# A change to a kernel

A Trainium2 kernel in raw Bass. Each change is traced through the code before it is run; then its result is given, and at the end why.

## The inputs

From the reference program:

~~~python
D_MODEL = 1024
BATCH = 1
SEQ = 256
DEPTH = 2
GRID_W = 64
CTX_LEN = 256
D_MIX = D_MODEL
CONF_W = D_MIX // 4
SCONV_W = D_MIX // 4
LRU_W = D_MIX // 2
MIX_HEAD_DIM = 64
MIX_HEADS = D_MIX // MIX_HEAD_DIM
CONF_K = 31
SCONV_K = 3
LRU_CONV_K = 4
CONF_PAD = ((CONF_K - 1) // 2, (CONF_K - 1) // 2)
SCONV_PAD = ((SCONV_K - 1) // 2, (SCONV_K - 1) // 2)
LRU_PAD = (LRU_CONV_K // 2, LRU_CONV_K - 1 - LRU_CONV_K // 2)
LRU_HEAD_DIM = 64
LRU_HEADS = LRU_W // LRU_HEAD_DIM
LRU_C = 8.0
D_FF = ((8 * D_MODEL // 3 + 127) // 128) * 128
N_EXPERTS = 8
TOP_K = 2
N_DENSE = (DEPTH + 1) // 2
N_MOE = DEPTH // 2
EPS = 1e-6
SPLITS = (CONF_W, 2 * CONF_W, 2 * CONF_W + SCONV_W, 2 * CONF_W + 2 * SCONV_W,
          2 * CONF_W + 3 * SCONV_W, 2 * CONF_W + 3 * SCONV_W + LRU_W)
W_IN_COLS = 2 * CONF_W + 3 * SCONV_W + 2 * LRU_W
C_X_START = SPLITS[4]
C_X_END = SPLITS[5]
kernel_name = 'hybrid_conformer_shortconv_rglru_moe_dit'
~~~

The reference program's inputs, by name, type and shape:

~~~text
x: float32 [1, 256, 1024]
c: float32 [1, 1024]
ctx: float32 [1, 256, 1024]
c_ctx: float32 [1024]
w_mod: float32 [2, 1024, 6144]
b_mod: float32 [2, 6144]
g_norm1: float32 [2, 1024]
g_norm2: float32 [2, 1024]
w_in: float32 [2, 1024, 2304]
conf_w: float32 [2, 31, 256]
conf_b: float32 [2, 256]
conf_ln_g: float32 [2, 256]
conf_ln_b: float32 [2, 256]
sconv_w: float32 [2, 3, 256]
lru_conv_w: float32 [2, 4, 512]
lru_conv_b: float32 [2, 512]
lru_wa: float32 [2, 2, 8, 64, 64]
lru_ba: float32 [2, 2, 512]
lru_wx: float32 [2, 2, 8, 64, 64]
lru_bx: float32 [2, 2, 512]
lru_lam: float32 [2, 2, 512]
g_mix: float32 [2, 1024]
w_out: float32 [2, 1024, 1024]
ffn_w1: float32 [1, 1024, 2816]
ffn_w3: float32 [1, 1024, 2816]
ffn_w2: float32 [1, 2816, 1024]
router_w: float32 [1, 1024, 8]
router_b: float32 [1, 8]
moe_w1: float32 [1, 8, 1024, 2816]
moe_w3: float32 [1, 8, 1024, 2816]
moe_w2: float32 [1, 8, 2816, 1024]
g_final: float32 [1024]
~~~

## The kernel

This version passes the check below. Parts that the changes do not touch are left out, as marked.

~~~python
import concourse.bass as bass
from concourse import mybir
from contextlib import ExitStack
F32 = mybir.dt.float32
F32R = mybir.dt.float32r
I32 = mybir.dt.int32
U32 = mybir.dt.uint32
ALU = mybir.AluOpType
ACT = mybir.ActivationFunctionType
AXX = mybir.AxisListType.X
P = 128
D = 1024
KD = D // P
NC = 256
NX = 256
T = NC + NX
GRID = 64
ROWS = NX // GRID
DFF = 2816
KF = DFF // P
KG = KF // 2
NE = 8
CAP = 128
# ... lines 24 to 29 left out
CW = 2048
RAW = 5
SPL = 3
WIN_ORDER = [0, 1, 4, 3, 2, 5, 6, 7, 8]
NWIN, NWOUT = 9, 4
UP, DOWN = 2 * KF // 2, KF // 2
PER_EXPERT = UP + DOWN
NORM1 = 8
GROUPS = 4
# ... lines 39 to 45 stand in the diff
    for name, rows in parts:
        COL[name] = row
        out.append((name, row, rows))
        row += rows
    return out, row
TABLES, COLS = [], 0
for _n, _parts in enumerate([
# ... lines 53 to 93 left out
POS = {c: n for n, c in enumerate(CHUNKS)}
def width(c):
    return KG * P if c[0] == "down" else CW
def program(nc, a, out, known, marks):
    def at(*name):
        return known[name] if known else 1
    ctx = ExitStack()
    with ctx:
        def sem(name):
            return ctx.enter_context(nc.semaphore(name))
        cursor = [-(-nc.sbuf_base // 64) * 64]
        def sb(name, shape, dt=F32):
            size = 4
            for s in shape[1:]:
                size *= s
            t = nc.alloc_sbuf_tensor_at(name, shape, dt, offset=cursor[0])
            cursor[0] += -(-size // 32) * 32
            return t
        ident = sb("ident", [P, P])
        ones_d = sb("ones_d", [P, P])
        ones_h = sb("ones_h", [P, KD, HEADS])
        eps = sb("eps", [P, 1])
# ... lines 116 to 118 left out
        modT = sb("modT", [P, 2, 48, 2])
# ... lines 120 to 124 left out
        xT = sb("xT", [P, KD, T])
        raw = sb("raw", [P, RAW, CW])
        w_hi = sb("w_hi", [P, SPL, CW], F32R)
        w_lo = sb("w_lo", [P, SPL, CW], F32R)
# ... lines 129 to 132 left out
        rs = sb("rs", [P, T])
# ... lines 134 to 148 left out
        la = sb("la", [P, 4, T])
        lm = sb("lm", [P, 4, T])
# ... lines 151 to 153 left out
        f_hi = sb("f_hi", [P, KG, T], F32R)
        f_lo = sb("f_lo", [P, KG, T], F32R)
        cursor[0] = area
        hT = sb("hT", [P, KD, NX])
        ht_hi = sb("ht_hi", [P, 2, D], F32R)
        ht_lo = sb("ht_lo", [P, 2, D], F32R)
        sel = sb("sel", [P, 2, CAP], F32R)
# ... lines 161 to 168 stand in the diff
        y_lo = sb("y_lo", [P, D], F32R)
        rw = sb("rw", [P, KD, NE])
        rb = sb("rb", [1, NE])
        iota_e = sb("iota_e", [P, NE])
        lg = sb("lg", [P, 2, NE])
        top = sb("top", [P, 2, 8])
        topi = sb("topi", [P, 2, 8], U32)
# ... lines 176 to 182 left out
        cw1 = sb("cw1", [P, 2, 1])
        warm = sb("warm", [P, 1])
        slot_w = sb("slot_w", [P, 1])
# ... lines 186 to 192 left out
        before = sb("before", [P, P])
# ... lines 194 to 196 left out
        fq = sb("fq", [P, KD, NX])
        fy = sb("fy", [P, KD, NX])
        fo = sb("fo", [P, 2, D])
        bank = [ctx.enter_context(nc.psum_tensor(f"bank{i}", [P, 512], F32)) for i in range(8)]
        MOD, STAT = bank[6], bank[7]
        pe_done, act_done, dve_done, pool_done = sem("pe_done"), sem("act_done"), sem("dve_done"), sem("pool_done")
        table_in, gate_in, rout_in, stored = sem("table_in"), sem("gate_in"), sem("rout_in"), sem("stored")
        raw_in = [sem(f"raw_in{s}") for s in range(RAW)]
        exp_in = [sem(f"exp_in{s}") for s in range(RAW)]
        fin_dve, fin_act, fin_pe = sem("fin_dve"), sem("fin_act"), sem("fin_pe")
        arrived, level = {}, [0] * RAW
        for n, c in enumerate(CHUNKS):
            level[n % RAW] += 32 if c[0] == "up" else 16
# ... lines 210 to 216 stand in the diff
                return ("xt", KD - 1)
            return ("lo", ORD[c]) if c in ORD else ("used",) + c
        def free_sem(c):
            return dve_done if c in ORD else pe_done
        lo = [0, NC]
        streams = [(0, 1), (1,)]
        def tok(s):
            return slice(s * NC, (s + 1) * NC)
        def colv(name, i, n=1):
            return PT[:, COL[name] + i:COL[name] + i + n]
        def vp_x(t, k):
            v = vp[:, t, NC + 2 * CONF_PAD:].rearrange("p (r w) -> p r w", r=ROWS)
# ... lines 229 to 242 left out
            if c[0] == "w_out":
                return a["w_out"][l].rearrange("(k p) c -> p k c", p=P)[:, :, 256 * c[2]:256 * c[2] + 256]
            if c[0] == "down":
                w = a["ffn_w2"][0].rearrange("(k p) c -> p k c", p=P)
                return w[:, KG * l:KG * l + KG, P * c[2]:P * c[2] + P]
            return (a["ctx"] if l == 0 else a["x"])[0].rearrange("(t p) c -> p t c", p=P)
# ... lines 249 to 254 stand in the diff
            return STAT[:, 0:256] if j % 2 else MOD[:, 256:512]
        def evacuated(c):
            if c[0] == "w_in" and c[2] != 3:
                return act_done, at("evac", ORD[c])
            if c[0] == "w_in":
                return dve_done, at("evac", ORD[c])
            if c[0] == "w_out":
                return dve_done, at("xT", "w_out", c[1], 2 * c[2] + 1)
            if c[0] == "up":
                return dve_done, at("hid", c[1], c[2])
            return dve_done, at("xT", "down", c[1], c[2])
        def y_low(i8, l, ts, dve, V):
            dve.wait_ge(act_done, at("y_hi", l, i8))
            V.scalar_tensor_tensor(h_lo[:, i8, ts], y[:, i8, ts], colv("g_mix", 8 * l + i8),
                                   h_hi[:, i8, ts].bitcast(F32), ALU.mult, ALU.subtract)\
                .then_inc(dve_done, dve_n("y_lo", l, i8))
        block = ctx.enter_context(nc.Block())
        @block.sync
        def _(sp):
            def load(c):
                n = POS[c]
                slot = raw[:, n % RAW, :]
                if n >= RAW:
                    sp.wait_ge(free_sem(CHUNKS[n - RAW]), at(*free_name(CHUNKS[n - RAW])))
                if c[0] == "up":
                    dst = slot.rearrange("p (k w c) -> p k w c", k=KD, w=2)
                    f = P * (KG * c[1] + c[2])
                    for w, name in enumerate(("ffn_w1", "ffn_w3")):
                        src = a[name][0].rearrange("(k p) c -> p k c", p=P)[:, :, f:f + P]
                        sp.dma_start(dst[:, :, w, :], src).then_inc(raw_in[n % RAW], 16)
                else:
                    k = {"x": 2, "down": KG}.get(c[0], KD)
                    dst = slot[:, 0:width(c)].rearrange("p (k c) -> p k c", k=k)
                    sp.dma_start(dst, weights(c)).then_inc(raw_in[n % RAW], 16)
            def gate_weights(l):
                for w, name in enumerate(("lru_wa", "lru_wx")):
                    for d in range(2):
                        src = a[name][l, d].rearrange("(t u) i j -> u i t j", u=2)
                        for u in range(2):
                            half = slice(64 * u, 64 * u + 64)
                            sp.dma_start(G[half, 8 * d + 4 * w:8 * d + 4 * w + 4, half], src[u])\
                              .then_inc(gate_in, 16)
            for n, (parts, _, _) in enumerate(TABLES):
                for name, row, rows in parts:
                    src = a[name]
                    dims = " ".join(f"a{i}" for i in range(len(src.shape)))
                    flat = src.rearrange(f"{dims} -> ({dims})") if len(src.shape) > 1 else src
                    sp.dma_start(rows_sb[row:row + rows, n, :], flat.rearrange("(r c) -> r c", c=P))\
# ... lines 303 to 305 left out
            sp.wait_ge(pool_done, at("G_zero"))
            gate_weights(0)
            for c in CHUNKS[2 + NORM1:]:
                if c == ("up", 0, 5):
                    sp.wait_ge(pe_done, at("gate", 0, 7))
                    gate_weights(1)
                load(c)
# ... lines 313 to 325 stand in the diff
                    sp.dma_start(slot.rearrange("p (k c) -> p k c", k=2), src.rearrange("k p c -> p k c"))\
                      .then_inc(exp_in[E_SLOT[j]], 16)
            K = at("per_expert", "dve")
            last = {E_SLOT[j]: j for j in range(PER_EXPERT)}
            def slot_free(j, shift):
                before = max([i for i in range(j) if E_SLOT[i] == E_SLOT[j]], default=None)
                if before is None:
                    sp.wait_ge(dve_done, at("e_lo", last[E_SLOT[j]]) - K + shift)
                elif before < SPL:
                    sp.wait_ge(dve_done, at("next_lo", before) - K + shift)
                else:
                    sp.wait_ge(dve_done, at("e_lo", before) + shift)
# ... lines 338 to 341 left out
            for c in CHUNKS[-RAW:]:
                sp.wait_ge(free_sem(c), at(*free_name(c)))
            sp.wait_ge(pe_done, at("mm", ORD[("w_out", 1, NWOUT - 1)]))
            sp.dma_start(rw[:, :, :], a["router_w"][0].rearrange("(k p) e -> p k e", p=P)).then_inc(rout_in, 16)
            sp.dma_start(rb[:, :], a["router_b"]).then_inc(rout_in, 16)
            for j in range(RAW):
                expert_chunk(0, j)
            sp.wait_ge(dve_done, at("first_lo", SPL - 1))
# ... lines 350 to 353 left out
            sp.wait_ge(dve_done, at("again"))
# ... lines 355 to 368 left out
        def _(pool):
            def own():
                if pool_n.n:
                    pool.wait_ge(pool_done, pool_n.n)
# ... lines 373 to 389 left out
            for h in range(2):
                own()
                nc.gpsimd.memset(flat[64 * h:64 * h + 64, h:h + (HEADS + 2) * (KD - 1) + 1:HEADS + 2], 1.0 / 64)\
                    .then_inc(pool_done, pool_n())
            own()
            nc.gpsimd.memset(G[:, :, :], 0.0).then_inc(pool_done, pool_n("G_zero"))
            for l in range(2):
                pool.wait_ge(pe_done, at("tables") if l == 0 else at("mm", ORD[("down", 1, KD - 1)]))
                own()
                nc.gpsimd.memset(vp[:, :, :], 0.0).then_inc(pool_done, pool_n())
                own()
                nc.gpsimd.memset(sp_[:, :, :], 0.0).then_inc(pool_done, pool_n())
                own()
                nc.gpsimd.memset(cxp[:, :, :, :], 0.0).then_inc(pool_done, pool_n("padded", l))
                pool.wait_ge(dve_done, at("sx_read", l))
                own()
                nc.gpsimd.memset(spread[:, :, :], 0.0).then_inc(pool_done, pool_n())
                own()
                view = spread[:, :, :].rearrange("q k (h c) -> q k h c", h=2)
                nc.gpsimd.affine_select(out=view, in_=view, compare_op=ALU.not_equal, fill=1.0, base=0,
                                        pattern=[[-2, KD], [-1, 2], [0, 64]], channel_multiplier=1)\
                    .then_inc(pool_done, pool_n("spread", l))
            pool.wait_ge(pe_done, at("mm", ORD[("w_out", 1, NWOUT - 1)]))
            own()
            nc.gpsimd.memset(one[:, :], 1.0).then_inc(pool_done, pool_n())
            own()
            nc.gpsimd.memset(all1[:, :], 1.0).then_inc(pool_done, pool_n())
            own()
            nc.gpsimd.memset(before[:, :], 1.0).then_inc(pool_done, pool_n())
            own()
            nc.gpsimd.iota(iota_s[:, :], pattern=[[1, CAP]], base=0, channel_multiplier=0,
                           allow_small_or_imprecise_dtypes=True).then_inc(pool_done, pool_n())
            own()
            nc.gpsimd.iota(iota_e[:, :], pattern=[[1, NE]], base=0, channel_multiplier=0,
                           allow_small_or_imprecise_dtypes=True).then_inc(pool_done, pool_n())
# ... lines 425 to 430 stand in the diff
                return nc.tensor.matmul(dst, lhsT, rhs, start=first, stop=last)
            def split_mm(dst, w, x, first, last):
                mm(dst, w[0], x[0], first, False)
                mm(dst, w[0], x[1], False, False)
                return mm(dst, w[1], x[0], False, last)
            pe.wait_ge(table_in, 16 * sum(len(parts) for parts, _, _ in TABLES))
            pe.wait_ge(pool_done, at("ident"))
            for n, (_, rows, _) in enumerate(TABLES):
                i = nc.tensor.transpose(STAT[:, P * n:P * n + rows], rows_sb[0:rows, n, :], ident[0:rows, 0:rows])
            i.then_inc(pe_done, pe_n("tables"))
            for s in range(2):
                pe.wait_ge(raw_in[s], 16)
            for d in range(KD):
                if d >= 6:
                    pe.wait_ge(dve_done, at("xT", "in", d - 6))
# ... lines 446 to 449 left out
                i.then_inc(pe_done, pe_n("xt", d))
            rows_left = []
            def columns():
                while rows_left:
                    l, j = rows_left.pop(0)
                    pe.wait_ge(dve_done, at("mod_row", l, j))
                    if (l, j) == (0, 0):
                        pe.wait_ge(pool_done, at("fold"))
# ... lines 458 to 460 left out
                    i.then_inc(pe_done, pe_n("mod_col", l, j))
            def modulation(l, j):
                c = ("mod", l, j)
                slot = POS[c] % RAW
# ... lines 465 to 502 left out
            for l in range(2):
# ... lines 504 to 560 left out
                for g in range(2):
                    for i11 in range(KG):
# ... lines 563 to 571 left out
                        i.then_inc(pe_done, pe_n("mm", ORD[c]))
                        modulations(c)
                    for d in range(KD):
# ... lines 575 to 581 left out
                        i.then_inc(pe_done, pe_n("mm", ORD[c]))
                        modulations(c)
            pe.wait_ge(rout_in, 32)
            pe.wait_ge(pool_done, at("routing"))
# ... lines 586 to 590 left out
            i.then_inc(pe_done, pe_n("logits"))
            pe.wait_ge(*evacuated(("w_out", 1, NWOUT - 1)))
            for t in range(2):
                for k in range(KD):
                    i = nc.tensor.transpose(bank[2 * t + k // 4][:, P * (k % 4):P * (k % 4) + P],
                                            hT[:, k, P * t:P * t + P], ident[:, :])
                i.then_inc(pe_done, pe_n("ht", t))
            pe.wait_ge(dve_done, at("mask"))
            mm(MOD[:, RANK:RANK + NE], before[:, :], mask[:, 0, :], True, True)
            mm(MOD[:, RANK + NE:RANK + 2 * NE], all1[:, :], mask[:, 0, :], True, False)
            mm(MOD[:, RANK + NE:RANK + 2 * NE], before[:, :], mask[:, 1, :], False, True)
            for t in range(2):
# ... lines 603 to 653 stand in the diff
                            cols = slice(D * kk + 512 * half, D * kk + 512 * half + 512)
# ... lines 655 to 678 stand in the diff
            marks[("per_expert", "pe")] = pe_n.n - n0
            pe_n.n, pe_n.again = n0, True
            pe.wait_ge(dve_done, at("again"))
            with pe.Fori(0, MORE, 1) as r:
                left = pe.value_load(again_i[0:1, 0, bass.ds(r, 1)], min_val=0, max_val=NE)
# ... lines 684 to 692 stand in the diff
                    pe.wait_ge(fin_dve, at("fin_y", d))
                    i = nc.tensor.transpose(bank[2 * t + d // 4][:, P * (d % 4):P * (d % 4) + P],
                                            fy[:, d, P * t:P * t + P], ident[:, :])
                i.then_inc(fin_pe, fpe_n("fin_turn", t))
        @block.scalar
        def _(act):
            def hi(s):
# ... lines 700 to 704 left out
                if s >= SPL:
                    act.wait_ge(pe_done, at("mm", s - SPL))
                nc.scalar.activation(w_hi[:, s % SPL, 0:n], raw[:, POS[c] % RAW, 0:n], ACT.Copy)\
                    .then_inc(act_done, act_n("hi", s))
            def squares(l, w, ts, ready):
                for d in range(KD):
                    act.wait_ge(dve_done, at("xT", *ready, d))
                    if d >= 2:
                        act.wait_ge(pe_done, at("ms", l, w, d - 2))
                    nc.scalar.activation(sq[:, d % 2, ts], xT[:, d, ts], ACT.Square)\
                        .then_inc(act_done, act_n("sq", l, w, d))
                act.wait_ge(pe_done, at("ms", l, w, KD - 1))
                nc.scalar.activation(rs[:, ts], STAT[:, ts], ACT.Sqrt, bias=eps[:, :])\
                    .then_inc(act_done, act_n("sd", l, w))
            def h_high(l, w, which, dst, name):
                for d in range(KD):
                    act.wait_ge(dve_done, at("t", l, w, d))
                    for s in which:
                        shift = modT[:, l, 8 * (0 if w == 1 else 3) + d, s:s + 1]
# ... lines 724 to 735 left out
            for l in range(2):
# ... lines 737 to 770 left out
                def gates(d, t):
# ... lines 772 to 778 left out
                    nc.scalar.activation(lr[:, t, :], b[0][:, :], ACT.Tanh, scale=0.5,
                                         bias=colv("lru_ba", 8 * l + q)).then_inc(act_done, act_n())
                    nc.scalar.activation(li[:, t, :], b[1][:, :], ACT.Tanh, scale=0.5,
                                         bias=colv("lru_bx", 8 * l + q)).then_inc(act_done, act_n("gate_read", l, q))
                    act.wait_ge(act_done, act_n.n - 1)
                    k = 8 * l + q
                    nc.scalar.activation(la[:, t, :], lr[:, t, :], ACT.Exp, scale=cln[:, k:k + 1],
                                         bias=cln[:, k:k + 1]).then_inc(act_done, act_n())
                    nc.scalar.activation(lr[:, t, :], lr[:, t, :], ACT.Tanh, scale=clp[:, k:k + 1],
                                         bias=clp[:, k:k + 1]).then_inc(act_done, act_n())
# ... lines 789 to 806 left out
                for t in range(2):
                    act.wait_ge(dve_done, at("conf_n", l, t))
                    nc.scalar.activation(y[:, t, ts], y[:, t, ts], ACT.Silu, scale=colv("conf_ln_g", 2 * l + t),
                                         bias=colv("conf_ln_b", 2 * l + t)).then_inc(act_done, act_n("conf_y", l, t))
# ... lines 811 to 834 left out
                for g in range(2):
                    for i11 in range(KG):
                        s = ORD[("up", g, i11)]
                        act.wait_ge(pe_done, at("mm", s))
                        if i11 >= 2:
                            act.wait_ge(dve_done, at("hid", g, i11 - 2))
                        nc.scalar.activation(tb[:, i11 % 2, :], bank[2 * (s % 3)][:, :], ACT.Silu)\
                            .then_inc(act_done, act_n("silu", g, i11))
                        act.wait_ge(dve_done, at("hid", g, i11))
                        nc.scalar.activation(f_hi[:, i11, :], sq[:, i11 % 2, :], ACT.Copy)\
                            .then_inc(act_done, act_n("f_hi", g, i11))
                        hi(s + SPL)
                    for d in range(KD):
                        s = ORD[("down", g, d)]
                        act.wait_ge(pe_done, at("mm", s))
                        hi(s + SPL)
            h_high(1, 2, (1,), hT, "h")
            for t in range(2):
                act.wait_ge(pe_done, at("ht", t))
                for half in range(2):
                    nc.scalar.activation(ht_hi[:, t, 512 * half:512 * half + 512], bank[2 * t + half][:, :], ACT.Copy)\
                        .then_inc(act_done, act_n("ht_hi", t, half))
            act.wait_ge(dve_done, at("gap"))
            nc.scalar.activation(pr[:, :, 1], pr[:, :, 0], ACT.Exp).then_inc(act_done, act_n("gap_exp"))
            Kp, Kd, Ka = (at("per_expert", x) for x in ("pe", "dve", "act"))
            def e_hi(j, shift, level, name):
                act.wait_ge(exp_in[E_SLOT[j]], e_arrived[j] + level)
                if name != "first_hi":
# ... lines 863 to 885 stand in the diff
                        for half in range(2):
                            nc.scalar.activation(y_hi[:, 512 * half:512 * half + 512], bank[4 + half][:, :], ACT.Copy,
                                                 scale=slot_w[:, :]).then_inc(act_done, act_n("e_y_hi", half))
                    if n < PER_EXPERT:
                        e_hi(n, pp, turn_no * e_level[E_SLOT[n]], "e_hi")
# ... lines 891 to 914 stand in the diff
            marks[("per_expert", "act")] = act_n.n - n0
            act_n.n, act_n.again = n0, True
            act.wait_ge(dve_done, at("again"))
            with act.Fori(0, MORE, 1) as r:
                left = act.value_load(again_i[0:1, 0, bass.ds(r, 1)], min_val=0, max_val=NE)
                with act.If(left > 0):
# ... lines 921 to 927 stand in the diff
                nc.scalar.activation(fo[:, t, 0:512], bank[2 * t][:, :], ACT.Copy)\
                    .then_inc(fin_act, fact_n("fin_o", t))
        @block.vector
        def _(dve):
            V = nc.vector
            def own(back=0):
                dve.wait_ge(dve_done, dve_n.n - back)
            def low(s):
# ... lines 936 to 939 left out
                V.tensor_tensor(w_lo[:, s % SPL, 0:n], raw[:, POS[SPLIT[s]] % RAW, 0:n],
                                w_hi[:, s % SPL, 0:n].bitcast(F32), ALU.subtract).then_inc(dve_done, dve_n("lo", s))
            def inverse_rms(l, w):
                ts = slice(lo[l] if w == 2 else 0, T)
                dve.wait_ge(act_done, at("sd", l, w))
                V.reciprocal(rs[:, ts], rs[:, ts]).then_inc(dve_done, dve_n())
            def normed(l, w, which, low_part):
                def t_of(d):
# ... lines 948 to 951 left out
                    for s in which:
                        i = V.scalar_tensor_tensor(tb[:, d % 2, tok(s)], xT[:, d, tok(s)], amp[:, l, w - 1, d, s:s + 1],
                                                   rs[:, tok(s)], ALU.mult, ALU.mult)
                        i.then_inc(dve_done, dve_n(*(("t", l, w, d) if s == which[-1] else ())))
                def lo_of(d):
                    dve.wait_ge(act_done, at("h_hi", l, w, d))
                    for s in which:
                        shift = modT[:, l, 8 * (0 if w == 1 else 3) + d, s:s + 1]
# ... lines 960 to 999 left out
                V.tensor_copy(xT[:, d, :], bank[d % 6][:, :]).then_inc(dve_done, dve_n("xT", "in", d))
# ... lines 1001 to 1255 left out
            V.tensor_scalar(pos[:, :, 0:NE], pos[:, :, 0:NE], -1.0, None, ALU.add).then_inc(dve_done, dve_n())
            V.tensor_scalar(rev[:, :], iota_e[:, :], -1.0, float(NE), ALU.mult, ALU.add).then_inc(dve_done, dve_n())
# ... lines 1258 to 1269 left out
            for t in range(2):
                for half in range(2):
                    cols = slice(512 * half, 512 * half + 512)
                    dve.wait_ge(act_done, at("ht_hi", t, half))
                    V.tensor_tensor(ht_lo[:, t, cols], bank[2 * t + half][:, :], ht_hi[:, t, cols].bitcast(F32),
                                    ALU.subtract).then_inc(dve_done, dve_n())
            Kp, Ka, Kd = (at("per_expert", x) for x in ("pe", "act", "dve"))
            def pick(column, name, shift):
                dve.wait_ge(dve_done, dve_n.n + shift)
                V.tensor_copy(pos1[:, :, :], pos[:, :, column]).then_inc(dve_done, dve_n())
                V.tensor_copy(cw1[:, :, :], comb[:, :, column]).then_inc(dve_done, dve_n())
                dve.wait_ge(dve_done, dve_n.n + shift)
                for t in range(2):
                    V.tensor_scalar(sel[:, t, :], iota_s[:, :], pos1[:, t, :], None, ALU.is_equal)\
                        .then_inc(dve_done, dve_n(*((name,) if t else ())))
            def e_low(j, shift, high, name):
# ... lines 1286 to 1307 stand in the diff
                            cols = slice(512 * half, 512 * half + 512)
                            dve.wait_ge(act_done, at("e_y_hi", half) + ae)
# ... lines 1310 to 1340 stand in the diff
            own()
            for r in range(MORE + 1):
                e = dve.value_load(again_i[0:1, 1, r:r + 1], min_val=0, max_val=NE - 1)
                V.tensor_scalar(pos[:, :, NE + r:NE + r + 1], pos[:, :, bass.ds(e, 1)], -float(CAP), None,
                                ALU.add).then_inc(dve_done, dve_n())
# ... lines 1346 to 1352 stand in the diff
            K = dve_n.n - n0
            marks[("per_expert", "dve")] = K
            dve.wait_ge(dve_done, n0 + NE * K)
            dve_n.n, dve_n.again = n0, True
            with dve.Fori(0, MORE, 1) as r:
                left = dve.value_load(again_i[0:1, 0, bass.ds(r, 1)], min_val=0, max_val=NE)
# ... lines 1359 to 1365 stand in the diff
            V.reciprocal(rs[:, 0:NX], rs[:, 0:NX]).then_inc(fin_dve, fdve_n())
            dve.wait_ge(fin_dve, fdve_n.n)
            for d in range(KD):
                V.scalar_tensor_tensor(fy[:, d, :], xT[:, d, NC:T], colv("g_final", d), rs[:, 0:NX],
                                       ALU.mult, ALU.mult).then_inc(fin_dve, fdve_n("fin_y", d))
            for t in range(2):
                dve.wait_ge(fin_act, at("fin_o", t))
                V.tensor_copy(fo[:, t, 512:D], bank[2 * t + 1][:, :])\
                    .then_inc(fin_dve, fdve_n(*(("fin_out",) if t else ())))
_INS = ["x", "c", "ctx", "c_ctx", "w_mod", "b_mod", "g_norm1", "g_norm2", "w_in", "conf_w", "conf_b", "conf_ln_g",
        "conf_ln_b", "sconv_w", "lru_conv_w", "lru_conv_b", "lru_wa", "lru_ba", "lru_wx", "lru_bx", "lru_lam",
        "g_mix", "w_out", "ffn_w1", "ffn_w3", "ffn_w2", "router_w", "router_b", "moe_w1", "moe_w3", "moe_w2",
# ... lines 1378 to 1395 left out
~~~

## The check

Each version is built for the chip and then run in the instruction-level simulator with its race detector on. The run must end, and the outputs must be finite and agree with the reference within bounds. A version can fail by a data race, a semaphore race, a deadlock, NaN or inf, wrong values, a read of memory that it has not written, or a refusal by the build. The simulator fills memory that was never written with NaN and refuses most reads of bytes that still belong to an earlier tile.

## Change 1, to the kernel above

~~~diff
--- before.py
+++ after.py
@@ -39,7 +39,20 @@
 MOD_W = 32
 E_SLOT = [s for n in (5, 5, 4, 5, 5, 4, 5) for s in range(n)]
 assert len(E_SLOT) == PER_EXPERT and max(E_SLOT) < RAW
-GATHER = UP + 2
+GATHER = UP + 4
+UPC = [(m, 2 * q, 2, 1024 * g, 1024) for g in range(2) for m in range(2) for q in range(4)]
+UPC += [c for m in range(2) for c in ((m, 0, 4, 2048, 512), (m, 4, 4, 2048, 512), (m, 0, 8, 2560, 256))]
+assert len(UPC) == UP
+PARTS = 6
+W1_FIRST, W3_FIRST = (0, 8, 16), (4, 12, 19)
+SILU_AT = {0: 3, 1: 3, 2: 11, 3: 11, 4: 18, 5: 19}
+HID_AT = {0: 7, 1: 7, 2: 15, 3: 15, 4: 20, 5: 21}
+TURN_AT = {0: 8, 1: 9, 2: 16, 3: 17, 4: 22, 5: 23}
+SEL_AT, PICK_AT = 5, UP
+def part_cols(p):
+    return 512 if p < PARTS - 1 else 256
+def parts_at(where, j):
+    return [p for p in range(PARTS) if where[p] == j]
 COL = {}
 def table(parts):
     row, out = 0, []
@@ -161,8 +174,8 @@
         selT = sb("selT", [P, NX], F32R)
         hc_hi = sb("hc_hi", [P, KD, CAP], F32R)
         hc_lo = sb("hc_lo", [P, KD, CAP], F32R)
-        gs = sb("gs", [P, 2, 256])
-        hid = sb("hid", [P, DFF])
+        gs = sb("gs", [P, 2, 512])
+        hid = sb("hid", [P, 2, 512])
         hd_hi = sb("hd_hi", [P, KF, CAP], F32R)
         hd_lo = sb("hd_lo", [P, KF, CAP], F32R)
         y_hi = sb("y_hi", [P, D], F32R)
@@ -210,7 +223,7 @@
             arrived[c] = level[n % RAW]
         e_arrived, e_level = [], [0] * RAW
         for j in range(PER_EXPERT):
-            e_level[E_SLOT[j]] += 32 if j < UP else 16
+            e_level[E_SLOT[j]] += 16
             e_arrived.append(e_level[E_SLOT[j]])
         def free_name(c):
             if c[0] == "x":
@@ -249,6 +262,7 @@
         pe_n, act_n, dve_n, pool_n = (Count(marks) for _ in range(4))
         fpe_n, fact_n, fdve_n = (Count(marks) for _ in range(3))
         LOGIT, RANK = 256, 288
+        BACK = (2, 3, 6, 7)
         def mod_rows(l, j):
             if l == 0 and j < NORM1:
                 return bank[j % 6][:, 0:256]
@@ -313,13 +327,11 @@
             def expert_chunk(e, j):
                 slot = raw[:, E_SLOT[j], :]
                 if j < UP:
-                    fc, half = j // 2, j % 2
-                    dst = slot.rearrange("p (k w c) -> p k w c", k=4, w=2)
-                    for w, name in enumerate(("moe_w1", "moe_w3")):
-                        src = a[name][0].rearrange("e (k p) c -> (e k) p c", p=P)
-                        src = src[bass.ds(e * KD + 4 * half, 4), :, 256 * fc:256 * fc + 256]
-                        sp.dma_start(dst[:, :, w, :], src.rearrange("k p c -> p k c"))\
-                          .then_inc(exp_in[E_SLOT[j]], 16)
+                    m, k0, nk, c0, nc_ = UPC[j]
+                    src = a[("moe_w1", "moe_w3")[m]][0].rearrange("e (k p) c -> (e k) p c", p=P)
+                    src = src[bass.ds(e * KD + k0, nk), :, c0:c0 + nc_]
+                    sp.dma_start(slot.rearrange("p (k c) -> p k c", k=nk), src.rearrange("k p c -> p k c"))\
+                      .then_inc(exp_in[E_SLOT[j]], 16)
                 else:
                     src = a["moe_w2"][0].rearrange("e (k p) c -> (e k) p c", p=P)
                     src = src[bass.ds(e * KF + 2 * (j - UP), 2), :, :]
@@ -425,6 +437,9 @@
             own()
             nc.gpsimd.affine_select(out=before[:, :], in_=before[:, :], compare_op=ALU.is_gt, fill=0.0, base=0,
                                     pattern=[[1, P]], channel_multiplier=-1).then_inc(pool_done, pool_n("routing"))
+            for nothing in (y_hi, y_lo, selT):
+                own()
+                nc.gpsimd.memset(nothing[:, :].bitcast(F32), 0.0).then_inc(pool_done, pool_n(*(("no_y",) if nothing is selT else ())))
         @block.tensor
         def _(pe):
             def mm(dst, lhsT, rhs, first, last):
@@ -603,51 +618,72 @@
                 i = mm(MOD[:, RANK + 2 * NE:RANK + 3 * NE], all1[:, :], mask[:, t, :], t == 0, t == 1)
             i.then_inc(pe_done, pe_n("rank"))
             Kd, Ka = at("per_expert", "dve"), at("per_expert", "act")
-            def gather(name):
-                for part, (src, b) in enumerate(((ht_hi, 6), (ht_lo, 0))):
-                    for k in range(KD):
-                        for t in range(2):
-                            i = mm(bank[b + k // 4][:, P * (k % 4):P * (k % 4) + P],
-                                   src[:, t, P * k:P * k + P], sel[:, t, :], t == 0, t == 1)
-                    i.then_inc(pe_done, pe_n(name, part))
+            def gather(name, part):
+                src, b = ((ht_hi, 6), (ht_lo, 0))[part]
+                for k in range(KD):
+                    for t in range(2):
+                        i = mm(bank[b + k // 4][:, P * (k % 4):P * (k % 4) + P],
+                               src[:, t, P * k:P * k + P], sel[:, t, :], t == 0, t == 1)
+                i.then_inc(pe_done, pe_n(name, part))
+            def back(d0, done, count, name):
+                for d in range(d0, d0 + 4):
+                    dst = bank[BACK[d // 2]][:, 256 * (d % 2):256 * (d % 2) + 256]
+                    mm(dst, y_hi[:, P * d:P * d + P], selT[:, :], True, False)
+                    i = mm(dst, y_lo[:, P * d:P * d + P], selT[:, :], False, True)
+                i.then_inc(done, count(name, d0 // 4))
             def expert(turn_no):
                 de, ae = turn_no * Kd, turn_no * Ka
-                def turn(fc):
-                    pe.wait_ge(dve_done, at("e_hid", fc) + de)
-                    if fc >= 2:
-                        pe.wait_ge(dve_done, at("e_hd", fc - 2) + de)
+                def turn(p):
+                    pe.wait_ge(dve_done, at("e_hid", p) + de)
+                    if p >= 2:
+                        pe.wait_ge(dve_done, at("e_hd", p - 2) + de)
                     else:
                         pe.wait_ge(act_done, at("e_selT") + ae)
                         pe.wait_ge(dve_done, at("e_slot_w") + de)
-                    for t in range(2):
-                        o = 256 * fc + P * t
-                        j = nc.tensor.transpose(bank[2 + fc % 2][:, P * t:P * t + P], hid[:, o:o + P], ident[:, :])
-                    j.then_inc(pe_done, pe_n("e_turn", fc))
+                    for t in range(part_cols(p) // P):
+                        i = nc.tensor.transpose(bank[6 + p % 2][:, P * t:P * t + P],
+                                                hid[:, p % 2, P * t:P * t + P], ident[:, :])
+                    i.then_inc(pe_done, pe_n("e_turn", p))
+                def up(j):
+                    m, k0, nk, c0, nc_ = UPC[j]
+                    s = j % SPL
+                    pe.wait_ge(dve_done, at("next_lo", j) - Kd + de if j < SPL else at("e_lo", j) + de)
+                    for kk in range(nk):
+                        for o in range(0, nc_, 512):
+                            n = min(512, nc_ - o)
+                            at_ = nc_ * kk + o
+                            i = split_mm(bank[2 * m + (c0 + o) // 512 % 2][:, 0:n],
+                                         (hc_hi[:, k0 + kk, :], hc_lo[:, k0 + kk, :]),
+                                         (w_hi[:, s, at_:at_ + n], w_lo[:, s, at_:at_ + n]),
+                                         k0 + kk == 0, k0 + kk == KD - 1)
+                    i.then_inc(pe_done, pe_n("e_mm", j))
                 pe.wait_ge(act_done, at("next_hc") - Ka + ae)
-                pe.wait_ge(dve_done, at("next_hc_lo") - Kd + de)
                 for j in range(UP):
-                    fc, s = j // 2, j % SPL
-                    pe.wait_ge(dve_done, at("next_lo", j) - Kd + de if j < SPL else at("e_lo", j) + de)
-                    if j % 2 == 0 and fc >= 2:
-                        pe.wait_ge(dve_done, at("e_hid", fc - 2) + de)
-                    for kk in range(4):
-                        k, cols = 4 * (j % 2) + kk, slice(512 * kk, 512 * kk + 512)
-                        i = split_mm(bank[fc % 2][:, :], (hc_hi[:, k, :], hc_lo[:, k, :]),
-                                     (w_hi[:, s, cols], w_lo[:, s, cols]), k == 0, k == KD - 1)
-                    i.then_inc(pe_done, pe_n("e_mm", j))
-                    if j == 1:
-                        pe.wait_ge(dve_done, at("e_add", KD - 1) - Kd + de)
+                    if j in W1_FIRST[1:]:
+                        pe.wait_ge(act_done, at("e_silu", 2 * W1_FIRST.index(j) - 1) + ae)
+                    if j == W3_FIRST[0]:
+                        pe.wait_ge(dve_done, at("e_add", 3) + de)
+                    elif j in W3_FIRST:
+                        pe.wait_ge(dve_done, at("e_hid", 2 * W3_FIRST.index(j) - 1) + de)
+                    up(j)
+                    if j == 0:
+                        for half in range(2):
+                            pe.wait_ge(dve_done, at("e_y", half) - Kd + de)
+                            back(4 * half, pe_done, pe_n, "e_back")
+                    if j == SEL_AT:
+                        pe.wait_ge(dve_done, at("e_add", KD - 1) + de)
                         for t in range(2):
-                            mm(bank[3][:, 256:257], sel[:, t, :].bitcast(F32), cw1[:, t, :], t == 0, t == 1)
+                            mm(bank[6][:, 256:257], sel[:, t, :].bitcast(F32), cw1[:, t, :], t == 0, t == 1)
                         for t in range(2):
-                            i = nc.tensor.transpose(bank[2][:, P * t:P * t + P], sel[:, t, :].bitcast(F32), ident[:, :])
+                            i = nc.tensor.transpose(bank[6][:, P * t:P * t + P], sel[:, t, :].bitcast(F32), ident[:, :])
                         i.then_inc(pe_done, pe_n("e_turned"))
-                    elif j % 2:
-                        turn(fc - 1)
+                    for p in parts_at(TURN_AT, j):
+                        turn(p)
                 for j in range(UP, PER_EXPERT):
                     s = j % SPL
                     pe.wait_ge(dve_done, at("e_lo", j) + de)
-                    pe.wait_ge(dve_done, at("e_hd", j - UP) + de)
+                    if (j - UP) % 2 == 0:
+                        pe.wait_ge(dve_done, at("e_hd", (j - UP) // 2) + de)
                     for kk in range(2):
                         k = 2 * (j - UP) + kk
                         for half in range(2):
@@ -655,24 +691,20 @@
                             i = split_mm(bank[4 + half][:, :], (hd_hi[:, k, :], hd_lo[:, k, :]),
                                          (w_hi[:, s, cols], w_lo[:, s, cols]), k == 0, k == KF - 1)
                     i.then_inc(pe_done, pe_n("e_mm", j))
-                    if j == UP:
-                        turn(DOWN - 1)
+                    for p in parts_at(TURN_AT, j):
+                        turn(p)
                     if j == GATHER:
                         pe.wait_ge(dve_done, at("next_sel") + de)
-                        gather("next_gather")
-                for d in range(KD):
-                    dst = bank[(6, 7, 2, 3)[d // 2]][:, 256 * (d % 2):256 * (d % 2) + 256]
-                    if d % 4 == 0:
-                        pe.wait_ge(dve_done, at("e_y", d // 4) + de)
-                    if d == 0:
-                        pe.wait_ge(act_done, at("next_hc") + ae)
-                    mm(dst, y_hi[:, P * d:P * d + P], selT[:, :], True, False)
-                    mm(dst, y_lo[:, P * d:P * d + P], selT[:, :], False, True)\
-                        .then_inc(pe_done, pe_n("e_back", d))
+                        pe.wait_ge(dve_done, at("e_hd", PARTS - 1) + de)
+                        gather("next_gather", 0)
+                    if j == GATHER + 1:
+                        gather("next_gather", 1)
             pe.wait_ge(dve_done, at("first_sel"))
-            gather("first_gather")
+            for part in range(2):
+                gather("first_gather", part)
             pe.wait_ge(act_done, at("first_hc"))
-            pe.wait_ge(dve_done, at("first_hc_lo"))
+            pe.wait_ge(dve_done, at("first_lo", SPL - 1))
+            pe.wait_ge(pool_done, at("no_y"))
             n0 = pe_n.n
             with pe.Fori(0, NE, 1) as e:
                 expert(e)
@@ -684,9 +716,12 @@
                 with pe.If(left > 0):
                     expert(r + NE)
                 pe.nop()
+            pe.wait_ge(fin_dve, at("last_y"))
+            for half in range(2):
+                back(4 * half, fin_pe, fpe_n, "last_back")
             for d in range(KD):
                 pe.wait_ge(fin_dve, at("fin_sq", d))
-                i = mm(STAT[:, 0:NX], ones_d[:, :], fq[:, d, :], d == 0, d == KD - 1)
+                i = mm(bank[5][:, 0:NX], ones_d[:, :], fq[:, d, :], d == 0, d == KD - 1)
             i.then_inc(fin_pe, fpe_n("fin_ms"))
             for t in range(2):
                 for d in range(KD):
@@ -863,23 +898,25 @@
                     act.wait_ge(pe_done, at("e_mm", (j - SPL) % PER_EXPERT) + shift)
                 nc.scalar.activation(w_hi[:, j % SPL, :], raw[:, E_SLOT[j], :], ACT.Copy)\
                     .then_inc(act_done, act_n(name, j))
-            def gathered(shift, which, name):
-                act.wait_ge(pe_done, at(which, 0) + shift)
+            def gathered(shift, which, part, name):
+                act.wait_ge(pe_done, at(which, part) + shift)
+                dst, b = ((hc_hi, 6), (hc_lo, 0))[part]
                 for half in range(2):
-                    nc.scalar.activation(hc_hi[:, 4 * half:4 * half + 4, :],
-                                         bank[6 + half][:, :].rearrange("p (k c) -> p k c", c=CAP), ACT.Copy)\
-                        .then_inc(act_done, act_n(*((name,) if half else ())))
+                    nc.scalar.activation(dst[:, 4 * half:4 * half + 4, :],
+                                         bank[b + half][:, :].rearrange("p (k c) -> p k c", c=CAP), ACT.Copy)\
+                        .then_inc(act_done, act_n(*((name,) if half and part else ())))
             def expert(turn_no):
                 pp, de = turn_no * Kp, turn_no * Kd
                 act.wait_ge(act_done, at("table") - Ka + turn_no * Ka)
                 nc.scalar.activation(warm[:, :], eps[:, :], ACT.Silu).then_inc(act_done, act_n("table"))
-                def hd_high(fc):
-                    act.wait_ge(pe_done, at("e_turn", fc) + pp)
-                    nc.scalar.activation(hd_hi[:, 2 * fc:2 * fc + 2, :],
-                                         bank[2 + fc % 2][:, 0:256].rearrange("p (k c) -> p k c", c=CAP), ACT.Copy)\
-                        .then_inc(act_done, act_n("e_hd_hi", fc))
+                def hd_high(p):
+                    n = part_cols(p) // P
+                    act.wait_ge(pe_done, at("e_turn", p) + pp)
+                    nc.scalar.activation(hd_hi[:, 4 * p:4 * p + n, :],
+                                         bank[6 + p % 2][:, 0:n * P].rearrange("p (k c) -> p k c", c=CAP), ACT.Copy)\
+                        .then_inc(act_done, act_n("e_hd_hi", p))
                 for j in range(PER_EXPERT):
-                    fc, n = j // 2, j + SPL
+                    n = j + SPL
                     act.wait_ge(pe_done, at("e_mm", j) + pp)
                     if j == PER_EXPERT - 1:
                         act.wait_ge(dve_done, at("e_slot_w") + de)
@@ -891,24 +928,23 @@
                     else:
                         n -= PER_EXPERT
                         e_hi(n, pp, (turn_no + 1) * e_level[E_SLOT[n]], "next_hi")
-                    if j == 1:
+                    if j == SEL_AT:
                         act.wait_ge(pe_done, at("e_turned") + pp)
-                        nc.scalar.activation(selT[:, :], bank[2][:, 0:NX], ACT.Copy)\
+                        nc.scalar.activation(selT[:, :], bank[6][:, 0:NX], ACT.Copy)\
                             .then_inc(act_done, act_n("e_selT"))
-                    if j % 2 and j < UP:
-                        if fc >= 2:
-                            act.wait_ge(dve_done, at("e_hid", fc - 2) + de)
-                        nc.scalar.activation(gs[:, fc % 2, :], bank[fc % 2][:, 0:256], ACT.Silu)\
-                            .then_inc(act_done, act_n("e_silu", fc))
-                        if fc >= 1:
-                            hd_high(fc - 1)
-                    if j == UP:
-                        hd_high(DOWN - 1)
-                    if j == GATHER + 1:
-                        gathered(pp, "next_gather", "next_hc")
+                    for p in parts_at(TURN_AT, j - 1):
+                        hd_high(p)
+                    for p in parts_at(SILU_AT, j):
+                        if p >= 2:
+                            act.wait_ge(dve_done, at("e_hid", p - 2) + de)
+                        nc.scalar.activation(gs[:, p % 2, 0:part_cols(p)], bank[p % 2][:, 0:part_cols(p)], ACT.Silu)\
+                            .then_inc(act_done, act_n("e_silu", p))
+                    if j in (GATHER + 1, GATHER + 2):
+                        gathered(pp, "next_gather", j - GATHER - 1, "next_hc")
             for j in range(SPL):
                 e_hi(j, 0, 0, "first_hi")
-            gathered(0, "first_gather", "first_hc")
+            for part in range(2):
+                gathered(0, "first_gather", part, "first_hc")
             n0 = act_n.n
             with act.Fori(0, NE, 1) as e:
                 expert(e)
@@ -921,7 +957,7 @@
                     expert(r + NE)
                 act.nop()
             act.wait_ge(fin_pe, at("fin_ms"))
-            nc.scalar.activation(rs[:, 0:NX], STAT[:, 0:NX], ACT.Sqrt, bias=eps[:, :])\
+            nc.scalar.activation(rs[:, 0:NX], bank[5][:, 0:NX], ACT.Sqrt, bias=eps[:, :])\
                 .then_inc(fin_act, fact_n("fin_sd"))
             for t in range(2):
                 act.wait_ge(fin_pe, at("fin_turn", t))
@@ -1286,22 +1322,23 @@
                 dve.wait_ge(act_done, at(high, j) + shift)
                 V.tensor_tensor(w_lo[:, j % SPL, :], raw[:, E_SLOT[j], :], w_hi[:, j % SPL, :].bitcast(F32),
                                 ALU.subtract).then_inc(dve_done, dve_n(name, j))
-            def gathered(shift, which, name):
-                dve.wait_ge(pe_done, at(which, 1) + shift)
-                for half in range(2):
-                    V.tensor_copy(hc_lo[:, 4 * half:4 * half + 4, :],
-                                  bank[half][:, :].rearrange("p (k c) -> p k c", c=CAP))\
-                        .then_inc(dve_done, dve_n(*((name,) if half else ())))
+            def add_back(d, done, level, count, name):
+                dve.wait_ge(done, level)
+                V.scalar_tensor_tensor(xT[:, d, NC:T],
+                                       bank[BACK[d // 2]][:, 256 * (d % 2):256 * (d % 2) + 256],
+                                       modT[:, 1, 40 + d, 1:2], xT[:, d, NC:T], ALU.mult, ALU.add)\
+                    .then_inc(*count(name, d))
             def expert(turn_no):
                 pp, ae, de = turn_no * Kp, turn_no * Ka, turn_no * Kd
-                def hd_low(fc):
-                    dve.wait_ge(act_done, at("e_hd_hi", fc) + ae)
-                    V.tensor_tensor(hd_lo[:, 2 * fc:2 * fc + 2, :],
-                                    bank[2 + fc % 2][:, 0:256].rearrange("p (k c) -> p k c", c=CAP),
-                                    hd_hi[:, 2 * fc:2 * fc + 2, :].bitcast(F32), ALU.subtract)\
-                        .then_inc(dve_done, dve_n("e_hd", fc))
+                def hd_low(p):
+                    n = part_cols(p) // P
+                    dve.wait_ge(act_done, at("e_hd_hi", p) + ae)
+                    V.tensor_tensor(hd_lo[:, 4 * p:4 * p + n, :],
+                                    bank[6 + p % 2][:, 0:n * P].rearrange("p (k c) -> p k c", c=CAP),
+                                    hd_hi[:, 4 * p:4 * p + n, :].bitcast(F32), ALU.subtract)\
+                        .then_inc(dve_done, dve_n("e_hd", p))
                 for j in range(PER_EXPERT):
-                    fc, n = j // 2, j + SPL
+                    n = j + SPL
                     dve.wait_ge(pe_done, at("e_mm", j) + pp)
                     if j == PER_EXPERT - 1:
                         for half in range(2):
@@ -1310,31 +1347,29 @@
                             V.scalar_tensor_tensor(y_lo[:, cols], bank[4 + half][:, :], slot_w[:, :],
                                                    y_hi[:, cols].bitcast(F32), ALU.mult, ALU.subtract)\
                                 .then_inc(dve_done, dve_n("e_y", half))
+                    if 1 <= j <= KD // 2:
+                        for d in (2 * j - 2, 2 * j - 1):
+                            add_back(d, pe_done, at("e_back", d // 4) + pp,
+                                     lambda *name: (dve_done, dve_n(*name)), "e_add")
+                    if j == SEL_AT + 1:
+                        dve.wait_ge(dve_done, at("e_end") - Kd + de)
+                        dve.wait_ge(act_done, at("e_selT") + ae)
+                        V.tensor_copy(slot_w[:, :], bank[6][:, 256:257]).then_inc(dve_done, dve_n("e_slot_w"))
+                    for p in parts_at(HID_AT, j):
+                        w = part_cols(p)
+                        dve.wait_ge(act_done, at("e_silu", p) + ae)
+                        if p >= 2:
+                            dve.wait_ge(pe_done, at("e_turn", p - 2) + pp)
+                        V.tensor_tensor(hid[:, p % 2, 0:w], gs[:, p % 2, 0:w], bank[2 + p % 2][:, 0:w],
+                                        ALU.mult).then_inc(dve_done, dve_n("e_hid", p))
+                    for p in parts_at(TURN_AT, j - 2):
+                        hd_low(p)
                     if n < PER_EXPERT:
                         e_low(n, ae, "e_hi", "e_lo")
                     else:
                         e_low(n - PER_EXPERT, ae, "next_hi", "next_lo")
-                    if j == 1:
-                        dve.wait_ge(pe_done, at("e_turned") + pp)
-                        dve.wait_ge(dve_done, at("e_end") - Kd + de)
-                        V.tensor_copy(slot_w[:, :], bank[3][:, 256:257]).then_inc(dve_done, dve_n("e_slot_w"))
-                    if j % 2 and j < UP:
-                        dve.wait_ge(act_done, at("e_silu", fc) + ae)
-                        V.tensor_tensor(hid[:, 256 * fc:256 * fc + 256], gs[:, fc % 2, :], bank[fc % 2][:, 256:512],
-                                        ALU.mult).then_inc(dve_done, dve_n("e_hid", fc))
-                        if fc >= 1:
-                            hd_low(fc - 1)
-                    if j == UP:
-                        hd_low(DOWN - 1)
+                    if j == PICK_AT:
                         pick(bass.ds(turn_no + 1, 1), "next_sel", de)
-                    if j == GATHER + 1:
-                        gathered(pp, "next_gather", "next_hc_lo")
-                for d in range(KD):
-                    dve.wait_ge(pe_done, at("e_back", d | 1) + pp)
-                    V.scalar_tensor_tensor(xT[:, d, NC:T],
-                                           bank[(6, 7, 2, 3)[d // 2]][:, 256 * (d % 2):256 * (d % 2) + 256],
-                                           modT[:, 1, 40 + d, 1:2], xT[:, d, NC:T], ALU.mult, ALU.add)\
-                        .then_inc(dve_done, dve_n("e_add", d))
                 dve.wait_ge(dve_done, dve_n.n + de)
                 V.memset(slot_w[:, :], 0.0).then_inc(dve_done, dve_n("e_end"))
             pick(slice(0, 1), "first_sel", 0)
@@ -1346,7 +1381,6 @@
                 V.tensor_copy(comb[:, :, NE + r:NE + r + 1], comb[:, :, bass.ds(e, 1)]).then_inc(dve_done, dve_n())
             for j in range(SPL):
                 e_low(j, 0, "first_hi", "first_lo")
-            gathered(0, "first_gather", "first_hc_lo")
             n0 = dve_n.n
             with dve.Fori(0, NE, 1) as e:
                 expert(e)
@@ -1359,7 +1393,10 @@
                 with dve.If(left > 0):
                     expert(r + NE)
                 dve.nop()
+            V.memset(warm[:, :], 0.0).then_inc(fin_dve, fdve_n("last_y"))
             for d in range(KD):
+                add_back(d, fin_pe, at("last_back", d // 4), lambda *name: (fin_dve, fdve_n(*name)), "last_add")
+                dve.wait_ge(fin_dve, fdve_n.n)
                 V.tensor_tensor(fq[:, d, :], xT[:, d, NC:T], xT[:, d, NC:T], ALU.mult)\
                     .then_inc(fin_dve, fdve_n("fin_sq", d))
             dve.wait_ge(fin_act, at("fin_sd"))
~~~

### Trace

1. Hunks in order.
- Constants: GATHER 24 to 26; UPC of 22 chunks (16 plus 6); six parts; tables SILU_AT, HID_AT, TURN_AT.
- `gs` becomes [P,2,512] and `hid` [P,2,512].
- `e_level` rises 16 per chunk. `BACK` = banks 2, 3, 6, 7. Each up chunk is one DMA.
- Pool zeroes y_hi, y_lo, selT ("no_y").
- PE: `gather` per part, `back`, `turn`, `up`; the back product moves to the next turn at j = 0, and a last one uses fin_pe.
- ACT: `gathered` fills hc_hi and hc_lo; silu and hd_high move.
- DVE: `add_back`, slot_w copy, hid and hd_low move; `warm` memset gives "last_y".
- The final statistic goes from bank 7 to bank 5.

2. Space and shapes. `gs` grows 2048 B and `hid` shrinks 7168 B, so the area loses 5120 B. Chunk widths are 2*1024, 4*512 and 8*256, each 2048. `bass.ds(e * KD + k0, nk)` ends at k0+nk = 8 at most. No overflow.

3. Bank map, `2 * m + (c0 + o) // 512 % 2`. Group 0: parts 0, 1 in banks 0, 1; group 1: parts 2, 3 likewise; c0=2048 gives bank 0 (part 4), 2560 gives bank 1 (part 5). W3 uses banks 2 and 3. W1 chunks end at 3, 11, 17 and 18; W3 at 7, 15, 20 and 21. SILU_AT and HID_AT are never earlier. `start` is set only at k = 0, and a chunk's two groups sit in different banks, so neither clears the other's has_written bits.

4. exp_in. Is any wait satisfiable by two transfers in flight? Each chunk now adds 16, and `e_level` agrees. A slot is reloaded only after `slot_free` sees the earlier e_lo. For turn 0, next_lo(0) - K is n0-5, below first_lo(0) at n0-2, but `sp.wait_ge(dve_done, at("first_lo", SPL - 1))` precedes. The SP loop body is left out; its increments are unchanged in form.

5. PE entry to the first turn. `next_lo, j - Kd` is likewise too low at turn 0, which would matter without the new `pe.wait_ge(dve_done, at("first_lo", SPL - 1))`. It is there. next_hc - Ka is covered by first_hc, which names part 1, half 1, the last of four copies. The removed hc_lo waits on DVE are replaced by that, since ACT now writes both tiles.

6. j = 0. up(0) writes banks 0 and 1, last read by ACT's part 1 gather copy: next_hc. `back(0)` writes banks 2, 3, last read by e_hid 4, 5, for which turns 4 and 5 waited. `back(4)` writes 6, 7, last read by gather part 0 copies: next_hc. Turn 0 reads y_hi, y_lo and selT: Pool zeroed them, chained by `own()`, and PE waits no_y. The result adds 0 to xT. Later turns wait e_y, and DVE's e_y waits e_y_hi. selT is still the previous expert's, since ACT rewrites it only after e_turned at j = 5.

7. Does Pool's early write hit a live old tile? It follows `mm` of the last w_out, the same point after which `iota_e` in that area is written. The area's old tenants are partly left out, so the exact overlap cannot be formed. The norm buffers `tb` and `sq` are still live then, and where they lie is not printed.

8. Is memset through `.bitcast(F32)` into a tile read as F32R legal? Zero is exact under any rounding. Whether the builder objects to the writer's dtype, the Trainium skill does not say; this leaves a small doubt.

9. Adds. DVE at j = 1..4 does d = 0..7, waiting e_back(d//4). PE issues both backs before mm 1, so no cycle arises. j = 4 on PE waits e_add(3), done at DVE j = 2. That releases banks 2, 3. j = 5 waits e_add(7), done at DVE j = 4, which needs only e_mm(4). That releases bank 6 for selT and bank 7 for turn 1.

10. slot_w. ACT at j = 5 copies selT from bank 6; DVE at j = 6 waits e_selT, then reads column 256, so the two never read the bank together. turn(0) after mm 8 waits for both. The DVE wait e_end - Kd + de is n0 at turn 0: satisfied.

11. Mid expert. PE j = 8 needs e_silu(1), ACT j = 3. PE j = 12 needs e_hid(1), DVE j = 7. hid(2) at DVE 15 needs e_silu(2), ACT 11, and e_turn(0), after mm 8. PE j = 16 needs e_silu(3). turn(2) after mm 16 needs e_hd(0): hd_high ACT 9, hd_low DVE 10. PE j = 19 needs e_hid(3), DVE 15. No wait points forward.

12. Tail. hid(4) at 20 waits e_turn(2) after 16; hid(5) at 21 waits e_turn(3) after 17. turn(4) after 22 waits e_hd(2), DVE 18; turn(5) after 23 waits e_hd(3), DVE 19. Down chunks wait e_hd((j-22)//2): j = 24 takes part 1, which holds k = 4..7; j = 32 takes part 5, with k = 20, 21. Both match.

13. Gather at 26 needs next_sel (DVE 22) and e_hd(5) (ACT 24, DVE 25). The latter frees banks 6, 7. Part 1 after mm 27 writes banks 0, 1, free since silu(5). ACT copies at 27 and 28 wait their own parts; PE's last read of hc_hi and hc_lo was mm 21. pick at DVE 22 rewrites sel and cw1, last read before e_turned. Closed by e_mm(22).

14. Reuse across turns. gs slots 0, 1 at ACT j = 3: e_hid(4), (5) were waited by PE before later e_mm. Banks 4 and 5 at j = 22: e_y waited at j = 0. y_hi rewritten by ACT at 32 after e_mm(32), past the back reads.

15. Ending. The `warm` memset follows the expert's `dve.wait_ge(dve_done, dve_n.n + de)`, which covers e_y, so last_y really implies y_lo is complete. ACT's write of `warm` precedes e_y_hi, which DVE waited for. Its gather copies from banks 6, 7 at j = 27 precede next_hi(2), also waited by DVE. last_back(d//4) orders each add; a fin_dve wait precedes each fq product. Bank 5 was read before last_y. fin transposes wait fin_y, later than the bank 2, 3 adds. A skipped extra turn changes nothing, since y_hi and selT stay.

16. Operands: each DVE instruction takes one PSUM tensor, Pool touches SBUF only, and matmul outputs reach 512 columns at most. `.then_inc(*count(name, d))` unpacks a semaphore and a count as the plain form does.

17. Weighing. No printed line gives a fault. The riskiest new access is the turn 0 read of y_hi, y_lo and selT, closed by `pe.wait_ge(pool_done, at("no_y"))`. What remains is the unseen overlay and the F32R writer. The forecast is a pass.

Verdict before the run: it passes the check (chance of passing: 80 in 100).

### Result

The version passed the check. It also gave the right result on a Trainium2 chip.

## Why change 1 passed

A near version failed with a data race:

~~~text
PsumBankConflict: PSUM bank conflict (core 0): DVE READ(bank7) and the earlier PE WRITE(bank7) both use PSUM bank 7, partitions 0-31, and nothing orders them: the earlier instruction is PE instruction #7990 and engine DVE is only synchronized with PE instructions through #7985.
Prior Instruction I-6549 :  PE Matmult wait:S[fin_dve]>=11 out=[dt.float32@bank7_set:[[512, 128], [1, 256]]] in=[dt.float32@fq_123_set+1024:[[2048, 128], [1, 256]], dt.float32@ones_d_50_set:[[128, 128], [1, 128]]] start_tensor_calc=False stop_tensor_calc=False tile_size=(128, 128) tile_position=(0, 0) 
[cut]
~~~

From that version to this one:

~~~diff
--- before.py
+++ after.py
@@ -722,5 +722,5 @@
             for d in range(KD):
                 pe.wait_ge(fin_dve, at("fin_sq", d))
-                i = mm(STAT[:, 0:NX], ones_d[:, :], fq[:, d, :], d == 0, d == KD - 1)
+                i = mm(bank[5][:, 0:NX], ones_d[:, :], fq[:, d, :], d == 0, d == KD - 1)
             i.then_inc(fin_pe, fpe_n("fin_ms"))
             for t in range(2):
@@ -958,5 +958,5 @@
                 act.nop()
             act.wait_ge(fin_pe, at("fin_ms"))
-            nc.scalar.activation(rs[:, 0:NX], STAT[:, 0:NX], ACT.Sqrt, bias=eps[:, :])\
+            nc.scalar.activation(rs[:, 0:NX], bank[5][:, 0:NX], ACT.Sqrt, bias=eps[:, :])\
                 .then_inc(fin_act, fact_n("fin_sd"))
             for t in range(2):
~~~

The final RMS sum was the easiest place to break. `back` now leaves its last products in `BACK = (2, 3, 6, 7)`, and channel blocks d = 6 and 7 sit in bank 7. DVE reads each block only when its loop reaches `add_back(d, ...)`, while PE starts the sum as soon as `fin_sq` for d = 0 arrives. The sum therefore needs a bank outside BACK. `mm(bank[5][:, 0:NX], ...)` supplies one, and ACT's Sqrt reads the same bank. Bank 5's last readers, `e_y_hi` and `e_y`, are complete before `last_y`, which PE awaits.

The near version used `STAT`, which is bank 7. fin_dve reaches 1 at last_y, and `fin_sq` for d is 3 + 2d, so the message's `fin_dve>=11` is d = 4; the `fq` offset 1024 = 4*256 agrees. The DVE read is likely `add_back` at d = 6. Its only wait on PE is `last_back` 1, likely #7985, five instructions before #7990. Nothing orders it against the sums for d = 0 to 4.

The d = 0 sum, with start set, would also overwrite bank 7 columns 0:256, the unread d = 6 product; wrong values are likely, not run. The deciding rule is the PSUM page's: two engines must not access one bank and quadrant at once. The message reports the missing order.

The trace in hindsight. Step 15 decided it: bank 5's readers finish before `last_y`, and each add waits for `last_back`. It never said why the sum had to leave bank 7, so the strongest risk was closed without being named, and step 17 ranked the turn 0 read of zeroed tiles higher. Steps 7 and 8 left open the overlay of Pool's early zeroing and the memset through `.bitcast(F32)` into F32R tiles; the build, the simulator pass and the correct chip result show no harm from either here. Step 4 rested partly on the SP loop, which is left out.

To carry over. When matmul results move into new PSUM banks and are drained block by block, check that any accumulation started during the drain writes a bank none of the unread blocks occupies.
